# A change to a kernel

A Trainium2 kernel in raw Bass. Each change is traced through the code before it is run; then its result is given, and at the end why.

## The inputs

From the reference program:

~~~python
D_MODEL = 1024
BATCH = 1
SEQ = 256
DEPTH = 4
N_MIXERS = 3
N_A = (DEPTH + 2) // 3
N_B = (DEPTH + 1) // 3
N_C = DEPTH // 3
EPS = 1e-6
CONV_W = 4
N_MEM = 256
M_D_INNER = 2 * D_MODEL
M_HEAD_DIM = 64
M_HEADS = M_D_INNER // M_HEAD_DIM
M_GROUPS = 8
M_STATE = 128
M_CONV_DIM = M_D_INNER + 2 * M_GROUPS * M_STATE
M_IN = M_D_INNER + M_CONV_DIM + M_HEADS
SSD_CHUNK = 64
DT_MIN = 1e-3
DT_MAX = 1e-1
H_EXPAND = 128
H_HEADS = D_MODEL // H_EXPAND
H_DV = D_MODEL // H_HEADS
HGRN_CHUNK = 32
G_HEAD_DIM = 128
G_QK_HEADS = D_MODEL // G_HEAD_DIM
G_V_HEADS = 2 * G_QK_HEADS
G_KEY_DIM = G_QK_HEADS * G_HEAD_DIM
G_VAL_DIM = G_V_HEADS * G_HEAD_DIM
G_CONV_DIM = 2 * G_KEY_DIM + G_VAL_DIM
G_IN = G_CONV_DIM + G_VAL_DIM + 2 * G_V_HEADS
GDN_CHUNK = 64
X_HEADS = 4
X_HEAD_DIM = D_MODEL // X_HEADS
D_FF = 2816
FFN_CONV_W = 3
DEPTH_2 = 1
PLE_DIM = 256
RMS_EPS = 1e-6
RWKV_HEADS = 8
RWKV_HEAD_DIM = 64
RWKV_WIDTH = RWKV_HEADS * RWKV_HEAD_DIM
DECAY_LORA = 64
AAA_LORA = 64
def setup_inputs(seed=0):
    out = dict(first_inputs(seed))
    for name, value in second_inputs(seed + 1).items():
        if name != "x":
            out[name + "_2"] = value
    return out
def setup_inputs(seed=0):
    import zlib
    import numpy as np
    out = dict(_drawn_inputs(seed))
    spreads = {}
    factors = {'ln_xattn': 3.755,
     'ln_mem': 3.092,
     'h_lower_bounds': 6.684,
     'f_conv_b': 3.03,
     'rwkv_ln_b_2': 4.698,
     'lambda_k2_2': 3.491,
     'b_group_2': 4.239,
     'b_expert_router_2': 12.938,
     'norm_ple_2': 3.701}
    for name, (base, spread) in spreads.items():
        noise = np.random.default_rng([zlib.crc32(name.encode()), seed]).standard_normal(out[name].shape)
        drawn = base * np.exp(spread * noise) if base else spread * noise
        out[name] = __import__('jax').numpy.asarray(drawn.astype(out[name].dtype))
    for name, factor in factors.items():
        out[name] = (out[name] * factor).astype(out[name].dtype)
    return out
~~~

## The kernel

This version passes the check below. Parts that the changes do not touch are left out, as marked.

~~~python
from contextlib import ExitStack, contextmanager
import concourse.bass as bass
from concourse import mybir
import numpy as np
F32, F32R = mybir.dt.float32, mybir.dt.float32r
ALU = mybir.AluOpType
ACT = mybir.ActivationFunctionType
AX = mybir.AxisListType
P = 128
SEQ = 256
D = 1024
TT = SEQ // P
# ... lines 13 to 90 left out
class Program:
    def __init__(self, eng, sems, name):
        self.eng, self.sems, self.name = eng, sems, name
# ... lines 94 to 104 left out
    def ahead(self, sem, n):
        return self.value(self.taken[sem] + n, sem)
    def one(self, sem):
        self.given[sem] = self.given.get(sem, 0) + 1
        return 1
    def own(self, sem):
        return self.value(self.given[sem], sem)
# ... lines 112 to 123 left out
        before = (dict(self.given), dict(self.taken), self.page)
# ... lines 125 to 142 left out
def build(nc, x_in, mem_in, p_in, pages_in, consts_in, cols_in, rows_in, smalls_in, final_in, out):
    total_pages = sum(pages_of(s) for s in PLAN)
    with ExitStack() as ctx:
# ... lines 146 to 151 left out
        sems = Semaphores(nc, ctx)
# ... lines 153 to 157 left out
        bufA, bufA_r = two_views("bufA", 32 * (SEQ + 3))
# ... lines 159 to 180 left out
        def bank(b, lo=0, n=512):
            return ps[:, b, lo:lo + n]
# ... lines 183 to 237 left out
            e.eng.wait_ge(sems["page_done"], e.value(e.page, "page_done"))
# ... lines 239 to 244 left out
            ins.then_inc(sems["page_done"], e.one("page_done"))
# ... lines 246 to 251 left out
            ins.then_inc(sems["page_done"], e.one("page_done"))
# ... lines 253 to 260 left out
            ins.then_inc(sems["page_done"], e.one("page_done"))
        def project_pe(e, n, page_fn, hsrc, phase=0):
            def some(k):
                for j in range(k):
                    e.eng.wait_ge(sems["projected_out"], e.take("projected_out"))
                    page_fn(e, hsrc, (j + phase) % 2)
            whole = n // RING if n >= 2 * RING else 0
            if whole:
                with e.repeat(whole, projected_out=RING, page_done=RING):
                    some(RING)
            some(n - whole * RING)
        def project_act(e, n, copy, **rates):
            whole = n // 2 if n >= 8 else 0
            if whole:
                with e.repeat(whole, projected_out=2, page_done=2, **rates) as i:
                    for j in range(2):
                        page_products(e)
                        copy(e, i * 2 + j, j).then_inc(sems["projected_out"], e.one("projected_out"))
            for j in range(2 * whole, n):
                page_products(e)
                copy(e, j, j % 2).then_inc(sems["projected_out"], e.one("projected_out"))
# ... lines 282 to 317 left out
        def split_page_act(e, n, highs=glu_highs):
# ... lines 319 to 322 left out
                e.eng.wait_ge(sems["page_done"], e.value(page - HIGHS + 1, "page_done"))
            nc.scalar.copy(highs[page % HIGHS], ring[:, slot, :]) \
# ... lines 325 to 345 left out
            ins.then_inc(sems["page_done"], e.one("page_done"))
# ... lines 347 to 355 left out
            ins.then_inc(sems["page_done"], e.one("page_done"))
# ... lines 357 to 367 left out
            ins.then_inc(sems["page_done"], e.one("page_done"))
# ... lines 369 to 405 left out
        def xattn_pe(e, l):
            e.eng.wait_ge(sems["parts_split"], e.take("parts_split"))
            for j in range(12):
                if j == 8:
                    split_turn_pe(e)
                e.eng.wait_ge(sems["projected_out"], e.take("projected_out"))
# ... lines 412 to 417 left out
            e.eng.wait_ge(sems["projected_out"], e.ahead("projected_out", 2))
# ... lines 419 to 449 left out
        def xattn_act(e, l):
# ... lines 451 to 459 left out
            for j in range(12):
# ... lines 461 to 463 left out
                nc.scalar.copy(into, bank(j % 2)).then_inc(sems["projected_out"], e.one("projected_out"))
# ... lines 465 to 476 left out
            for h in (0, 2):
                e.eng.wait_ge(sems["turned_act"], e.take("turned_act"))
                nc.scalar.copy(probsT[:, h, :, :], bank(2)).then_inc(sems["turned_out_act"], e.one("turned_out_act"))
            for h in range(XH):
                e.eng.wait_ge(sems["head_ready"], e.take("head_ready"))
                nc.scalar.copy(y_high[:, 2 * h:2 * h + 2, :], bank(h % 2)) \
# ... lines 483 to 540 left out
        def split_tokens_act(e):
            e.eng.wait_ge(sems["turned_out_act"], e.own("turned_out_act"))
            for kb in (0, 4):
                ins = nc.scalar.copy(hT_high[:, kb:kb + 2, :], hT[:, kb:kb + 2, :])
# ... lines 545 to 580 left out
            e.eng.wait_ge(sems["page_done"], e.value(e.page + n, "page_done"))
        def ffn_act(e, l):
# ... lines 583 to 587 left out
            def body(c, half, odd, first=False, last=False):
                after_page(e, 1)
                nc.scalar.copy(gpad[:, odd, :, 2:], bank(2 * odd)).then_inc(sems["gate_ready"], e.one("gate_ready"))
# ... lines 591 to 700 left out
        def moe_act(e):
# ... lines 702 to 704 left out
                .then_inc(sems["exponential_ready"], e.one("exponential_ready"))
            for k in range(EXPERTS // 2):
                e.eng.wait_ge(sems["weights_spread"], e.take("weights_spread"))
                nc.scalar.copy(expert_w[:, 2 * k:2 * k + 2, :], bank(2 + k % 2)) \
# ... lines 709 to 779 left out
            e.eng.wait_ge(sems["exponential_ready"], e.take("exponential_ready"))
# ... lines 781 to 830 left out
        def ple_act(e):
# ... lines 832 to 835 left out
            nc.scalar.copy(pleT[:, :, :], bank(2)).then_inc(sems["turned_out_act"], e.one("turned_out_act"))
# ... lines 837 to 857 left out
        def conv_project_act(e, pages):
            def one(p, odd):
                tiles = bass.ds(2 * p, 2)
                page_products(e)
                nc.scalar.copy(conved[:, tiles, CW - 1:], bank(odd)).then_inc(sems["raw_ready"], e.one("raw_ready"))
                e.eng.wait_ge(sems["taps_ready"], e.take("taps_ready"))
                e.eng.nop(nofuse=True)
                nc.scalar.activation(conved[:, tiles, CW - 1:], acc[:, odd, :, :], ACT.Silu) \
                    .then_inc(sems["projected_out"], e.one("projected_out"))
            with e.repeat(pages // 2, page_done=2, raw_ready=2, taps_ready=2, projected_out=2) as i:
# ... lines 868 to 889 left out
        def silu_columns(dst):
            def copy(e, j, b):
                e.eng.nop(nofuse=True)
                return nc.scalar.activation(dst[:, :, bass.ds(j * 256, 256)], bank(b), ACT.Silu)
            return copy
# ... lines 895 to 931 left out
        def mamba_pe(e, l):
# ... lines 933 to 946 left out
            e.eng.wait_ge(sems["projected_out"], e.ahead("projected_out", 2))
# ... lines 948 to 982 left out
        def mamba_act(e, l):
# ... lines 984 to 989 left out
            project_act(e, 8, silu_columns(mz))
# ... lines 991 to 1033 left out
                             lambda c: col("m_conv_b", c + a * 32))
            e.page += 24
            e.eng.wait_ge(sems["sums_ready"], e.take("sums_ready"))
            nc.vector.tensor_copy(m_sum, bank(5, 0, 2 * MH).rearrange("p (t n) -> p t n", t=TT))
            nc.vector.tensor_copy(m_rows[0:MH, :], bank(5, 128, SEQ)[0:MH, :])
            turn_dve(e, lambda ct: mx[:, :, ct * P:(ct + 1) * P], 8)
            for g in range(MG):
                e.eng.wait_ge(sems["cb_ready"], e.take("cb_ready"))
                nc.vector.tensor_tensor(cb[:, g, :], bank(g % 2, 0, 384), upto3, ALU.mult) \
                    .then_inc(sems["cb_masked"], e.one("cb_masked"))
            e.eng.wait_ge(sems["cb_masked"], e.own("cb_masked"))
            e.eng.wait_ge(sems[e.marked(f"x_turned_{l}")], e.reach(f"x_turned_{l}"))
            def by_head(ap):
                return ap.rearrange("p (h n) -> p h n", h=MH)
            for t in range(TT):
                ins = nc.vector.tensor_tensor(by_head(my[:, t, :]), by_head(mx[:, t, :]),
                                              row("m_d", a * MH, MH).unsqueeze(2).to_broadcast([P, MH, MP]), ALU.mult)
            ins.then_inc(sems["vector_step"], e.one("vector_step"))
            e.eng.wait_ge(sems["vector_step"], e.own("vector_step"))
            for t in range(TT):
                ins = nc.vector.tensor_tensor(by_head(mx[:, t, :]), by_head(mx[:, t, :]),
                                              m_dt[:, t, :].unsqueeze(2).to_broadcast([P, MH, MP]), ALU.mult)
            ins.then_inc(sems["inputs_scaled"], e.one("inputs_scaled"))
            def arg(h):
                e.eng.wait_ge(sems["decay_row_ready"], e.take("decay_row_ready"))
                nc.vector.tensor_scalar(m_decay[:, h % 3, 0:256], bank(2 + h % 2, 0, 256), m_sum[:, 0, h:h + 1], 0.0,
                                        ALU.subtract, ALU.min)
                nc.vector.tensor_scalar(m_decay[:, h % 3, 256:], bank(2 + h % 2, P, P), m_sum[:, 1, h:h + 1], 0.0,
                                        ALU.subtract, ALU.min) \
                    .then_inc(sems["decay_arg_ready"], e.one("decay_arg_ready"))
            arg(0)
            for h in range(MH):
                if h + 1 < MH:
                    arg(h + 1)
                e.eng.wait_ge(sems["decay_ready"], e.take("decay_ready"))
                if h >= 3:
                    e.eng.wait_ge(sems["head_done"], e.take("head_done"))
                nc.vector.tensor_tensor(m_mix[:, h % 3, :], m_decay[:, h % 3, :], cb[:, h // 4, :], ALU.mult) \
                    .then_inc(sems["mix_ready"], e.one("mix_ready"))
                if h % 8 == 0 and h:
                    heads_out(e, l, h // 8 - 1)
            heads_out(e, l, 3)
            e.eng.wait_ge(sems["head_done"], e.take("head_done", 3))
            nc.vector.tensor_tensor(my, my, mz, ALU.mult).then_inc(sems["vector_step"], e.one("vector_step"))
            e.eng.wait_ge(sems["vector_step"], e.own("vector_step"))
            group_scale_dve(e, my, mx, m_ss, m_root, m_rec, 256).then_inc(sems["gated_ready"], e.one("gated_ready"))
            turn_dve(e, lambda kb: yT[:, kb, :], 8, lambda kb: col("m_norm_w", a * 16 + kb))
            residual_dve(e, 8)
        def heads_out(e, l, k):
            e.eng.wait_ge(sems[e.marked(f"heads_{l}")], e.reach(f"heads_{l}", 8 * k + 8))
            for t in range(TT):
                v = my[:, t, k * 512:(k + 1) * 512]
                ins = nc.vector.tensor_tensor(v, v, bank(4 + 2 * (k % 2) + t), ALU.add)
            ins.then_inc(sems["heads_out"], e.one("heads_out"))
            e.eng.wait_ge(sems["heads_out"], e.own("heads_out"))
        HH, HC = 8, 32
        NCH = SEQ // HC
        def flat(buf, lo, *shape):
            n = int(np.prod(shape))
            names = "abcd"[:len(shape)]
            if len(shape) == 1:
                return buf[:, lo:lo + n]
            sizes = {k: v for k, v in zip(names, shape)}
            return buf[:, lo:lo + n].rearrange("p (%s) -> p %s" % (" ".join(names), " ".join(names)), **sizes)
        h_f = flat(bufA, 0, HH, SEQ)
        h_q = flat(bufA, 2048, HH, SEQ)
        h_g = flat(bufA, 4096, HH, SEQ)
        h_k = flat(bufA, 6144, HH, SEQ)
        h_v = flat(bufC, 0, TT, D)
        h_sum = flat(bufC, 2048, HH, SEQ)
        h_e = flat(bufE, 0, HH, SEQ)
        h_kend = flat(bufE, 2048, HH, SEQ)
        h_kt = flat(bufB, 0, TT, D)
        h_state = flat(bufB, 2048, HH, P)
        h_att = flat(bufB, 3072, HH, P)
        h_last = st[:, 128:192].rearrange("p (h c) -> p h c", h=HH)
        h_lb, h_lb1 = st[:, 192:200], st[:, 200:208]
        h_ex = st[:, 208:240].rearrange("p (l k) -> p l k", l=4)
        h_tot = st[:, 240:248]
        def hgrn_pe(e, l):
# ... lines 1114 to 1119 stand in the diff
            e.eng.wait_ge(sems["state_cleared"], e.take("state_cleared"))
            for t in range(TT):
                tok = slice(t * P, (t + 1) * P)
                for h in range(HH):
                    ins = nc.tensor.matmul(bank(h // 4, (h % 4) * P, P), h_k[:, h, tok], h_q[:, h, tok],
                                           start=True, stop=True)
                ins.then_inc(sems["scores_ready"], e.one("scores_ready"))
                e.eng.wait_ge(sems["h_scores_masked"], e.take("h_scores_masked"))
                for h in range(HH):
                    nc.tensor.matmul(bank(4 + h // 4, (h % 4) * P, P), h_v[:, t, h * P:(h + 1) * P], h_att[:, h, :],
                                     start=h % 4 == 0, stop=False, skip_group_check=True)
                for c in range(P // HC):
                    lo = c * HC
                    for h in range(HH):
                        ins = nc.tensor.matmul(bank(4 + h // 4, (h % 4) * P + lo, HC), h_state[:, h, :],
                                               h_q[:, h, t * P + lo:t * P + lo + HC],
                                               start=False, stop=c == 3, skip_group_check=True)
                    if c == 3:
                        ins.then_inc(sems["h_out_ready"], e.one("h_out_ready"))
                    if t == TT - 1 and c == 3:
                        break
                    for h in range(HH):
                        ins = nc.tensor.matmul(bank(6 + h // 4, (h % 4) * P, P), h_kt[lo:lo + HC, t, h * P:(h + 1) * P],
                                               h_v[lo:lo + HC, t, h * P:(h + 1) * P], start=True, stop=True)
                    ins.then_inc(sems["h_added_ready"], e.one("h_added_ready"))
                    e.eng.wait_ge(sems["h_state_ready"], e.take("h_state_ready"))
                e.eng.wait_ge(sems["h_out_copied"], e.take("h_out_copied"))
            for g in range(4):
                if g >= 2:
                    e.eng.wait_ge(sems["norm_sums_read"], e.take("norm_sums_read"))
                e.eng.wait_ge(sems["squares_ready"], e.take("squares_ready"))
                for j in range(2):
                    ins = nc.tensor.matmul(bank(g % 2, j * SEQ, SEQ), ones, h_kend[:, 2 * g + j, :], start=True, stop=True)
                ins.then_inc(sems["norm_sums_ready"], e.one("norm_sums_ready"))
            e.eng.wait_ge(sems["norm_sums_read"], e.take("norm_sums_read", 2))
            e.eng.wait_ge(sems["h_gated_ready"], e.take("h_gated_ready"))
            down_pe(e, 4, lambda kb: yT[:, kb, :])
        def hgrn_act(e, l):
            normed_act(e, lambda kb: col("ln_mix", l * KB + kb))
            e.eng.wait_ge(sems["exponent_ready"], e.take("exponent_ready"))
            nc.scalar.activation(h_ex, h_ex, ACT.Exp).then_inc(sems["exponential_ready"], e.one("exponential_ready"))
# ... lines 1161 to 1182 stand in the diff
                for b in range(2):
                    ins = nc.scalar.copy(yT[:, 4 * b:4 * b + 4, t * P:(t + 1) * P],
                                         bank(4 + b).rearrange("p (h s) -> p h s", h=4))
                ins.then_inc(sems["h_out_copied"], e.one("h_out_copied"))
            e.eng.wait_ge(sems["h_out_copied"], e.own("h_out_copied"))
            for g in range(4):
                nc.scalar.activation(h_kend[:, 2 * g:2 * g + 2, :], yT[:, 2 * g:2 * g + 2, :], ACT.Square) \
                    .then_inc(sems["squares_ready"], e.one("squares_ready"))
            for g in range(4):
                e.eng.wait_ge(sems["norm_sums_ready"], e.take("norm_sums_ready"))
                nc.scalar.activation(h_e[:, 2 * g:2 * g + 2, :], bank(g % 2), ACT.Sqrt, bias=const("eps", 0, 1),
                                     scale=1.0 / P).then_inc(sems["norm_sums_read"], e.one("norm_sums_read"))
            e.page += 4
        def hgrn_dve(e, l):
            normed_dve(e, lambda kb: col("ln_mix", l * KB + kb))
            logits = cols[:, COL_AT["h_lower_bounds"]:COL_AT["h_lower_bounds"] + 32].rearrange("p (l k) -> p l k", l=4)
            nc.vector.tensor_tensor(h_tot, logits[:, 0, :], logits[:, 1, :], ALU.max) \
               .then_inc(sems["vector_step"], e.one("vector_step"))
            e.eng.wait_ge(sems["vector_step"], e.own("vector_step"))
            nc.vector.tensor_tensor(h_tot, h_tot, logits[:, 2, :], ALU.max) \
               .then_inc(sems["vector_step"], e.one("vector_step"))
            e.eng.wait_ge(sems["vector_step"], e.own("vector_step"))
            nc.vector.tensor_tensor(h_tot, h_tot, logits[:, 3, :], ALU.max) \
               .then_inc(sems["vector_step"], e.one("vector_step"))
            e.eng.wait_ge(sems["vector_step"], e.own("vector_step"))
            nc.vector.tensor_tensor(h_ex, logits, h_tot.unsqueeze(1).to_broadcast([P, 4, KB]), ALU.subtract) \
                .then_inc(sems["exponent_ready"], e.one("exponent_ready"))
            e.eng.wait_ge(sems["exponential_ready"], e.take("exponential_ready"))
            nc.vector.tensor_tensor(h_tot, h_ex[:, 0, :], h_ex[:, 1, :], ALU.add) \
               .then_inc(sems["vector_step"], e.one("vector_step"))
            e.eng.wait_ge(sems["vector_step"], e.own("vector_step"))
            nc.vector.tensor_tensor(h_tot, h_tot, h_ex[:, 2, :], ALU.add) \
               .then_inc(sems["vector_step"], e.one("vector_step"))
            e.eng.wait_ge(sems["vector_step"], e.own("vector_step"))
            nc.vector.tensor_tensor(h_tot, h_tot, h_ex[:, 3, :], ALU.add) \
               .then_inc(sems["vector_step"], e.one("vector_step"))
            e.eng.wait_ge(sems["vector_step"], e.own("vector_step"))
            nc.vector.reciprocal(h_tot, h_tot).then_inc(sems["vector_step"], e.one("vector_step"))
            e.eng.wait_ge(sems["vector_step"], e.own("vector_step"))
            nc.vector.tensor_tensor(h_lb, h_ex[:, 1, :], h_tot, ALU.mult) \
               .then_inc(sems["vector_step"], e.one("vector_step"))
            e.eng.wait_ge(sems["vector_step"], e.own("vector_step"))
            nc.vector.tensor_scalar(h_lb1, h_lb, -1.0, 1.0, ALU.mult, ALU.add) \
               .then_inc(sems["vector_step"], e.one("vector_step"))
            e.eng.wait_ge(sems["vector_step"], e.own("vector_step"))
            e.page += 16
            e.eng.wait_ge(sems["exponential_ready"], e.take("exponential_ready"))
            nc.vector.tensor_scalar(h_e, h_e, 1.0, None, ALU.add).then_inc(sems["vector_step"], e.one("vector_step"))
            e.eng.wait_ge(sems["vector_step"], e.own("vector_step"))
            nc.vector.reciprocal(h_e, h_e).then_inc(sems["vector_step"], e.one("vector_step"))
            e.eng.wait_ge(sems["vector_step"], e.own("vector_step"))
            for kb in range(KB):
                ins = nc.vector.tensor_scalar(h_f[:, kb, :], h_e[:, kb, :], h_lb1[:, kb:kb + 1], h_lb[:, kb:kb + 1],
                                              ALU.mult, ALU.add)
            ins.then_inc(sems["vector_step"], e.one("vector_step"))
            e.eng.wait_ge(sems["vector_step"], e.own("vector_step"))
            nc.vector.tensor_scalar(h_k, h_f, -1.0, 1.0, ALU.mult, ALU.add) \
                .then_inc(sems["forget_ready"], e.one("forget_ready"))
            e.eng.wait_ge(sems["log_forget_ready"], e.take("log_forget_ready"))
            for kb in range(KB):
                ins = nc.vector.tensor_tensor_scan(h_sum[:, kb, :], const("restart32"), h_f[:, kb, :], 0.0,
                                                   ALU.mult, ALU.add)
            ins.then_inc(sems["h_sum_ready"], e.one("h_sum_ready"))
            e.eng.wait_ge(sems["h_sum_ready"], e.own("h_sum_ready"))
            for kb in range(KB):
                v = h_sum[:, kb, :].rearrange("p (c s) -> p c s", c=NCH)
                ins = nc.vector.tensor_tensor(h_kend[:, kb, :].rearrange("p (c s) -> p c s", c=NCH),
                                              v[:, :, HC - 1:HC].to_broadcast([P, NCH, HC]), v, ALU.subtract)
            ins.then_inc(sems["h_rest_ready"], e.one("h_rest_ready"))
            e.eng.wait_ge(sems["h_exp_ready"], e.take("h_exp_ready"))
            nc.vector.scalar_tensor_tensor(h_q, h_q, float(P) ** -0.5, h_e, ALU.mult, ALU.mult) \
                .then_inc(sems["h_qdec_ready"], e.one("h_qdec_ready"))
            e.eng.wait_ge(sems["h_exp_ready"], e.take("h_exp_ready", 2))
            nc.vector.tensor_tensor(h_kend, h_kend, h_k, ALU.mult).then_inc(sems["kend_ready"], e.one("kend_ready"))
            e.eng.wait_ge(sems["kend_ready"], e.own("kend_ready"))
            nc.vector.tensor_tensor(h_k, h_k, h_e, ALU.mult).then_inc(sems["decayed_ready"], e.one("decayed_ready"))
            nc.vector.memset(h_state, 0.0).then_inc(sems["state_cleared"], e.one("state_cleared"))
            turn_dve(e, lambda kb: h_kt[:, :, kb * P:(kb + 1) * P], 4)
            gla = const("gla").unsqueeze(1).to_broadcast([P, 4, P])
            for t in range(TT):
# ... lines 1263 to 1282 left out
            for g in range(4):
# ... lines 1284 to 1290 left out
                ins = nc.vector.tensor_tensor(v, v, h_g[:, 2 * g:2 * g + 2, :], ALU.mult)
# ... lines 1292 to 1314 left out
        def invert_act(e, P1):
            for lev in range(1, LEVELS):
                for z in range(2):
                    e.eng.wait_ge(sems["joint_product_ready"], e.take("joint_product_ready"))
                    nc.scalar.copy(P1[z], quad(bank(z))) \
# ... lines 1320 to 1364 left out
        def gdn_pe(e, l):
# ... lines 1366 to 1375 left out
            e.eng.wait_ge(sems["projected_out"], e.ahead("projected_out", 2))
# ... lines 1377 to 1447 left out
        def gdn_act(e, l):
# ... lines 1449 to 1452 left out
                .then_inc(sems["exponential_ready"], e.one("exponential_ready"))
            softplus_act(e, g_t1)
            conv_project_act(e, 16)
            project_act(e, 8, silu_columns(g_z))
# ... lines 1457 to 1469 left out
            for k in range(2):
                ins = nc.scalar.copy(g_kt[:, 512 * k:512 * k + 512], bank(k))
# ... lines 1472 to 1476 left out
            for b in range(4):
# ... lines 1478 to 1481 left out
                for z in range(2):
                    e.eng.wait_ge(sems["g_matrices_turned"], e.take("g_matrices_turned"))
                    nc.scalar.copy(g_mt[z], quad(bank(4 + z)))
                    nc.scalar.copy(g_attT[z], quad(bank(6 + z))).then_inc(sems["g_turned_out"], e.one("g_turned_out"))
                invert_act(e, g_dec)
                e.eng.wait_ge(sems["g_new_ready"], e.take("g_new_ready"))
                nc.scalar.copy(g_new[0], quad(bank(6))).then_inc(sems["g_new_out"], e.one("g_new_out"))
                e.eng.wait_ge(sems["g_out0_ready"], e.take("g_out0_ready"))
                nc.scalar.copy(g_o[:, 0, b * 512:(b + 1) * 512], bank(7))
                e.eng.wait_ge(sems["g_state_ready"], e.take("g_state_ready"))
                nc.scalar.copy(g_s, quad(bank(0))).then_inc(sems["g_state_out"], e.one("g_state_out"))
                e.eng.wait_ge(sems["g_new_ready"], e.take("g_new_ready"))
                nc.scalar.copy(g_new[2], quad(bank(3))).then_inc(sems["g_new_out"], e.one("g_new_out"))
                e.eng.wait_ge(sems["g_out1_ready"], e.take("g_out1_ready"))
                nc.scalar.copy(g_o[:, 1, b * 512:(b + 1) * 512], bank(4)) \
# ... lines 1497 to 1509 left out
            e.eng.wait_ge(sems["exponential_ready"], e.take("exponential_ready"))
# ... lines 1511 to 1572 left out
                    nc.vector.tensor_tensor(g_m[z], g_m[z], over4(const("after")), ALU.mult) \
# ... lines 1574 to 1625 left out
        def mixtwo_pe(e, l):
# ... lines 1627 to 1637 left out
            e.eng.wait_ge(sems["projected_out"], e.ahead("projected_out", 2))
# ... lines 1639 to 1717 left out
        def mixtwo_act(e, l):
            normed_act(e, lambda kb: col("norm_mix_2", kb))
            for j in range(7):
                page_products(e)
                nc.scalar.copy(r_raw[:, 2 * j:2 * j + 2, 1:], bank(j % 2)) \
                    .then_inc(sems["projected_out"], e.one("projected_out"))
            e.mark("r_raw_out", "projected_out")
            for j in range(6):
                page_products(e)
                nc.scalar.copy(d_qkv[:, :, j * 256:(j + 1) * 256], bank(1 - j % 2)) \
                    .then_inc(sems["projected_out"], e.one("projected_out"))
            e.mark("d_qkv_out", "projected_out")
            for j in range(8):
                page_products(e)
                nc.scalar.activation(x_gates[:, :, j * 256:(j + 1) * 256], bank(1 - j % 2), ACT.Sigmoid) \
                    .then_inc(sems["projected_out"], e.one("projected_out"))
            e.mark("x_gates_out", "projected_out")
# ... lines 1735 to 1745 left out
            for t in range(TT):
                ins = nc.scalar.copy(r_gate[:, t, :], bank(t))
# ... lines 1748 to 1759 left out
            nc.scalar.copy(r_bt, bank(5)).then_inc(sems["r_first_out"], e.one("r_first_out"))
            e.eng.wait_ge(sems["r_first_out"], e.own("r_first_out"))
            nc.scalar.copy(r_kt, bank(6)).then_inc(sems["r_first_out"], e.one("r_first_out"))
            for b in range(2):
                e.eng.wait_ge(sems["r_turned"], e.take("r_turned"))
                for z in range(2):
                    ins = nc.scalar.copy(r_mt[z], quad(bank(z)))
                ins.then_inc(sems["r_turned_out"], e.one("r_turned_out"))
                invert_act(e, r_p1)
                for z in range(2):
# ... lines 1770 to 1773 left out
                    nc.scalar.copy(r_u, bank(7, 0, 256).rearrange("p (m s) -> p m s", m=4)) \
                        .then_inc(sems["r_u_out"], e.one("r_u_out"))
                    e.eng.wait_ge(sems["r_y_ready"], e.take("r_y_ready"))
                    nc.scalar.copy(r_y[:, z, b * 256:(b + 1) * 256], bank(2, 0, 256)) \
# ... lines 1778 to 1924 left out
        def attention_pe(e):
# ... lines 1926 to 1955 left out
            for h in range(4):
# ... lines 1957 to 1959 left out
                if h == 0:
                    e.eng.wait_ge(sems["d_turned_out"], e.ahead("d_turned_out", 1))
# ... lines 1962 to 1986 left out
        def attention_act(e):
# ... lines 1988 to 1990 left out
            for g in (0, 2):
                e.eng.wait_ge(sems["turned_act"], e.take("turned_act"))
                dst = (d_qT, d_kT)[g // 2]
                nc.scalar.copy(dst[:, 0:2, :], bank(2)).then_inc(sems["turned_out_act"], e.one("turned_out_act"))
            e.eng.wait_ge(sems["exponent_ready"], e.take("exponent_ready"))
            nc.scalar.activation(d_lam[:, 2:4], d_lam[:, 0:2], ACT.Exp) \
                .then_inc(sems["exponential_ready"], e.one("exponential_ready"))
# ... lines 1998 to 2004 left out
            for h in range(4):
                e.eng.wait_ge(sems["d_turned"], e.take("d_turned"))
                nc.scalar.copy(d_pT[:, h, :], bank(h % 2, 0, 384)) \
                    .then_inc(sems["d_turned_out"], e.one("d_turned_out"))
            e.eng.wait_ge(sems["d_out_ready"], e.take("d_out_ready"))
            for t in range(TT):
                ins = nc.scalar.copy(d_o[:, t, :], bank(4 + t))
# ... lines 2012 to 2076 left out
            e.eng.wait_ge(sems["exponential_ready"], e.take("exponential_ready"))
# ... lines 2078 to 2186 left out
                    sp.wait_ge(sems["page_done"], i * RING + s + 1)
# ... lines 2188 to 2190 left out
                sp.wait_ge(sems["page_done"], page - RING + 1)
# ... lines 2192 to 2210 left out
        def _(act):
            e = Program(act, sems, "scalar")
            act.wait_ge(sems["constants_loaded"], 32)
            for k in range(2):
                nc.scalar.copy(st[:, 110 + k:111 + k], ones[:, 0:1]) \
                    .then_inc(sems["projected_out"], e.one("projected_out"))
# ... lines 2217 to 2316 left out
~~~

## The check

Each version is built for the chip and then run in the instruction-level simulator with its race detector on. The run must end, and the outputs must be finite and agree with the reference within bounds. A version can fail by a data race, a semaphore race, a deadlock, NaN or inf, wrong values, a read of memory that it has not written, or a refusal by the build. The simulator fills memory that was never written with NaN and refuses most reads of bytes that still belong to an earlier tile.

## Change 1, to the kernel above

~~~diff
--- before.py
+++ after.py
@@ -1114,6 +1114,7 @@
             norm_pe(e)
             project_pe(e, 12, page_wide_fm, hT)
             project_pe(e, 4, page_wide_tm, hT)
+            e.eng.wait_ge(sems["projected_out"], e.ahead("projected_out", 2))
             e.eng.wait_ge(sems["kend_ready"], e.take("kend_ready"))
             turn_pe(e, lambda kb, t: h_kend[:, kb, t * P:(t + 1) * P], 4)
             e.eng.wait_ge(sems["decayed_ready"], e.take("decayed_ready"))
@@ -1161,22 +1162,23 @@
             project_act(e, 4, lambda e, j, b: nc.scalar.copy(h_f[:, bass.ds(2 * j, 2), :], bank(b)))
             def silu_rows(dst):
                 return lambda e, j, b: nc.scalar.activation(dst[:, 2 * j:2 * j + 2, :], bank(b), ACT.Silu)
-            project_act(e, 4, silu_rows(h_q))
-            project_act(e, 4, silu_rows(h_g))
-            project_act(e, 4, lambda e, j, b: nc.scalar.copy(h_v[:, :, j * 256:(j + 1) * 256], bank(b)))
+            e.eng.wait_ge(sems["projected_out"], e.own("projected_out"))
             nc.scalar.activation(h_e, h_f, ACT.Exp, scale=-1.0) \
                 .then_inc(sems["exponential_ready"], e.one("exponential_ready"))
+            project_act(e, 4, silu_rows(h_q))
             e.eng.wait_ge(sems["forget_ready"], e.take("forget_ready"))
             nc.scalar.activation(h_f, h_f, ACT.Ln).then_inc(sems["log_forget_ready"], e.one("log_forget_ready"))
+            project_act(e, 4, silu_rows(h_g))
             e.eng.wait_ge(sems["h_sum_ready"], e.take("h_sum_ready"))
             nc.scalar.activation(h_last, h_sum[:, :, HC - 1::HC], ACT.Exp) \
-               .then_inc(sems["scalar_step"], e.one("scalar_step"))
+                .then_inc(sems["scalar_step"], e.one("scalar_step"))
             e.eng.wait_ge(sems["scalar_step"], e.own("scalar_step"))
             nc.scalar.activation(h_e, h_sum, ACT.Exp).then_inc(sems["h_exp_ready"], e.one("h_exp_ready"))
             e.eng.wait_ge(sems["h_qdec_ready"], e.take("h_qdec_ready"))
             nc.scalar.activation(h_e, h_sum, ACT.Exp, scale=-1.0).then_inc(sems["h_exp_ready"], e.one("h_exp_ready"))
             e.eng.wait_ge(sems["h_rest_ready"], e.take("h_rest_ready"))
             nc.scalar.activation(h_kend, h_kend, ACT.Exp).then_inc(sems["h_exp_ready"], e.one("h_exp_ready"))
+            project_act(e, 4, lambda e, j, b: nc.scalar.copy(h_v[:, :, j * 256:(j + 1) * 256], bank(b)))
             turn_act(e, lambda kb: h_kt[:, :, kb * P:(kb + 1) * P], 4)
             for t in range(TT):
                 e.eng.wait_ge(sems["h_out_ready"], e.take("h_out_ready"))
~~~

### Trace

1. Hunks, in order.
   - `hgrn_pe` gains `wait_ge(sems["projected_out"], e.ahead("projected_out", 2))` after the 16 pages.
   - `hgrn_act` gains `e.own("projected_out")` after the four `h_f` copies. The `Exp` of `h_f` into `h_e` moves up behind them.
   - The `h_q` projection follows that `Exp`, `h_g` follows the `Ln`, and `h_v` follows the `Exp` of `h_kend`. Banks 0 and 1 are touched, with `projected_out` and `page_done`.
   - The `h_last` continuation line changes only its indentation.

2. Does page order still match? PE runs 12 feature-major pages, then 4 token-major. ScalarE consumes h_f 0-3, h_q 4-7, h_g 8-11, h_v 12-15, the same order. Each `project_act(e, 4, ...)` takes the unrolled branch, since 4 < 8. Banks run 0,1,0,1 per call; PE's `(j + phase) % 2` gives page 0 bank 0, page 7 bank 1, and page 12 (new call, j=0) bank 0. They agree.

3. Count of the new PE wait. The scalar prologue gives 2 credits and PE takes one before each page. If N pages have been taken after page 16, `ahead` asks for N+2, and ScalarE reaches 2+N exactly at the last `h_v` copy. So it means that every projection has left PSUM, and it can be met. `taken` does not advance, so the next take asks for N+1, already reached.

4. Count of the new ScalarE wait. `own` uses `given["projected_out"]`, including the 2 prologue credits. After `h_f` page 3 the target is that copy's own increment, already issued ahead of the wait. The printed increments of this semaphore are all in ScalarE code, and `e.mark("r_raw_out", "projected_out")` also relies on its count being the total. The wait orders the four writes of `h_f` before `Exp` reads them. It does not stop PE, which still holds credits.

5. Is there a cycle?
   - ScalarE: `Exp`, h_q, wait `forget_ready`. VectorE reaches that increment from `exponential_ready` alone, with no page from PE.
   - ScalarE: `Ln`, h_g, wait `h_sum_ready`. VectorE needs only `log_forget_ready`.
   - ScalarE: first `h_exp_ready`, wait `h_qdec_ready`; VectorE multiplies `h_q` and returns it. `h_rest_ready` comes before that multiply. Two more `h_exp_ready` follow.
   - ScalarE then does h_v. PE may have filled banks 0 and 1 with pages 12 and 13 and stopped at the credit for page 14. It is not yet at `kend_ready`, and the h_v copies free it. No wait points backwards.

6. Are the operands written before VectorE reads them? `h_q` is written before the `h_exp_ready` that admits `nc.vector.scalar_tensor_tensor(h_q, h_q, ...)`. The Trainium skill's page on PSUM calls the ScalarE queue strict FIFO, and the four h_q activations sit in front of `Ln`, whose result passes through VectorE and back before that exponential. `h_g` is written before the first `h_exp_ready` too and is read only in the closing group loop. `h_f` is rewritten by VectorE only after `exponential_ready`, hence after `Exp` has read it.

7. PE's read of `h_v`: formerly `kend_ready` implied that h_v was out, because the copies stood before the `h_exp_ready` increments. Now `kend_ready` can be reached with h_v still in banks 0 and 1. Could turns or `scores_ready` matmuls, which write `bank(h // 4)` = 0 and 1, overrun the copies, or read `h_v` early? The added wait from step 3 stands before `turn_pe`, so both accesses follow the last copy.

8. What now overlaps the remaining projections? `h_e`/`h_kend` fill bufE 0..4095, `h_sum` bufC 2048..4095, `h_k` bufA 6144..8191, and `h_state` bufB 2048..3071 is cleared early, while PE may still read `hT`. `h_v` ends at bufC 2047 and `h_g` at bufA 6143, so named tiles do not intersect. The allocation of `hT` is in the omitted lines. It is used beside all these phase buffers, but its separateness cannot be proved here.

9. Turn handshake: `turn_act` follows h_v on ScalarE; VectorE may enter `turn_dve` earlier and simply waits for PE. `h_kt` occupies bufB 0..2047, below `h_state`. The turn helpers are left out, but PE enters them only after the new wait, with kend ready.

10. Legality: moved activations keep their operands, and the waits are ordinary. Weighing: no printed line shows a race or cycle. The riskiest new access is PE reusing banks 0 and 1 and reading `h_v`, closed by `e.ahead("projected_out", 2)`. The residue is where `hT` lives. The expectation is a clean run.

Verdict before the run: it passes the check (chance of passing: 87 in 100).

### Result

The version passed the check.

## Why change 1 passed

A near version failed with a data race:

~~~text
RaceCondition: Single-core race (core 0)
READ(bufA) without proper synchronization with prior op WRITE(bufA) which is Activation instruction #246, but this READ is only synchronized with Activation instructions through #245.
Prior Instruction I-11662 : ACT TensorCopy wait:S[page_done]>=84 out=[dt.float32@bufA_set+1024:[[8288, 128], [1, 512]]] in=[dt.float32@ps_set:[[4096, 128], [1, 512]]]  update:S[projected_out]++1
Current Instruction I-11665 : ACT Activation out=[dt.float32@bufE_set:[[4096, 128], [1, 2048]]] in=[dt.float32@bufA_set:[[8288, 128], [1, 2048]], 0, -1, 0] func=ActivationFunctionType.Exp  update:S[exponential_ready]++1
~~~

From that version to this one:

~~~diff
--- before.py
+++ after.py
@@ -1163,4 +1163,5 @@
             def silu_rows(dst):
                 return lambda e, j, b: nc.scalar.activation(dst[:, 2 * j:2 * j + 2, :], bank(b), ACT.Silu)
+            e.eng.wait_ge(sems["projected_out"], e.own("projected_out"))
             nc.scalar.activation(h_e, h_f, ACT.Exp, scale=-1.0) \
                 .then_inc(sems["exponential_ready"], e.one("exponential_ready"))
~~~

The move puts `nc.scalar.activation(h_e, h_f, ACT.Exp, scale=-1.0)` directly behind the four ScalarE copies that write `h_f`. The place most easily broken is that read of bufA. The line `e.eng.wait_ge(sems["projected_out"], e.own("projected_out"))` keeps it right: its target is the increment of the last copy.

The near version lacks only that line. Its message names the pair: the TensorCopy writing 512 columns of bufA from offset +1024, with `update:S[projected_out]++1`, and the `Exp` reading 2048 columns of bufA into bufE, "only synchronized with Activation instructions through #245" while the write is #246.

The rule comes from the message: a ScalarE read of what an earlier ScalarE instruction wrote needs a semaphore wait or an explicit drain. The VectorE page measures the same kind of stale read for a ScalarE accumulator output used as the next op's `scale`.

The second risk is on TensorE. `kend_ready` no longer implies that `h_v` has left banks 0 and 1. The added `e.ahead("projected_out", 2)` in `hgrn_pe` holds the turns and the score matmuls until all 16 pages are copied out. A version without that wait is not run.

On a chip. No chip run of this version is shown, and a pass in the simulator leaves that open.

The trace in hindsight. Step 4 decided it: the `own` wait "orders the four writes of `h_f` before `Exp` reads them", which is what the near version's message shows. Steps 3 and 7 close the other risk, the PE wait. 

Step 8 left the place of `hT` open because its allocation is left out, and step 9 rested on left-out turn helpers; the pass settles both for the checker. Step 4's view that all increments of `projected_out` are in ScalarE code rested on printed lines only, and the pass agrees with it.

To carry over. When a ScalarE activation is moved up directly behind the ScalarE copies that write its input, check for a wait on the last copy's own increment. When a projection moves later, check that TensorE still waits for its copies before reusing the banks.
